# A change to a kernel

A Trainium2 kernel in raw Bass. Each change is traced through the code before it is run; then its result is given, and at the end why.

## The inputs

From the reference program:

~~~python
D_MODEL = 1024
BATCH = 1
SEQ = 256
DEPTH = 2
MLA_HEADS = 16
MLA_Q_RANK = 384
MLA_KV_RANK = 256
MLA_NOPE = 64
MLA_ROPE = 32
MLA_QK = MLA_NOPE + MLA_ROPE
MLA_V = 64
ROPE_THETA = 10000.0
Q_BLOCK = 128
GLA_HEADS = 4
GLA_DK = D_MODEL // 2 // GLA_HEADS
GLA_DV = D_MODEL // GLA_HEADS
GLA_GATE_RANK = 16
GLA_TAU = 16.0
GLA_CHUNK = 64
PEER_HEADS = 8
PEER_NKEYS = 128
PEER_EXPERTS = PEER_NKEYS * PEER_NKEYS
PEER_QDIM = 128
PEER_HALF = PEER_QDIM // 2
PEER_TOPK = 16
PEER_BLOCK = 128
NORM_EPS = 1e-6
N_MLA = (DEPTH + 1) // 2
N_GLA = DEPTH // 2
DEPTH_2 = 1
CHUNK = 64
D_CONV = 1024
CONV_WIDTH = 3
HEAD_DIM = 64
N_HEADS = 16
D_ATT = N_HEADS * HEAD_DIM
N_GROUPS = 4
EXPERTS_PER_GROUP = 8
N_EXPERTS = N_GROUPS * EXPERTS_PER_GROUP
TOP_K = 2
D_EXPERT = 512
MOE_BLOCK = 256
EPS = 1e-6
SPLITS = (D_CONV, D_CONV, D_CONV, D_ATT, D_ATT, D_ATT, N_HEADS, D_MODEL, D_MODEL)
D_IN_PROJ = sum(SPLITS)
_drawn_inputs = setup_inputs
def setup_inputs(seed=0):
    out = dict(first_inputs(seed))
    for name, value in second_inputs(seed + 1).items():
        if name != "x":
            out[name + "_2"] = value
    return out
def setup_inputs(seed=0):
    import zlib
    import numpy as np
    out = dict(_drawn_inputs(seed))
    spreads = {}
    factors = {'gla_b_g': 3.02, 'conv_b_2': 4.092, 'norm_final_g_2': 2.881}
    for name, (base, spread) in spreads.items():
        noise = np.random.default_rng([zlib.crc32(name.encode()), seed]).standard_normal(out[name].shape)
        drawn = base * np.exp(spread * noise) if base else spread * noise
        out[name] = __import__('jax').numpy.asarray(drawn.astype(out[name].dtype))
    for name, factor in factors.items():
        out[name] = (out[name] * factor).astype(out[name].dtype)
    return out
~~~

## The kernel

This version passes the check below. Parts that the changes do not touch are left out, as marked.

~~~python
import numpy as np
import concourse.bass as bass
from concourse import mybir
from contextlib import ExitStack
P = 128
S, D = 256, 1024
NT = S // P
KD = D // P
BANK = 512
EPS = 1e-6
NEG = -1e30
QR, KVR, ROPE, NOPE, DV = 384, 256, 32, 64, 64
H, QK = 16, NOPE + ROPE
HALF = ROPE // 2
GH, GDK, GDV, GR, CH = 4, 128, 256, 16, 64
TAU = 16.0
PH, PK, NKEYS = 8, 16, 128
# ... lines 18 to 20 left out
FH, FD = 16, 64
NG, EPG, NE, F = 4, 8, 32, 512
SLOTS = 32
ROUNDS = S // SLOTS
GANG = P // SLOTS
QUADS = NE // GANG
PLACES = 8
NW, PIECE = 5, 2048
RU, RV = 9, 9
# ... lines 30 to 37 left out
STAGES = BEFORE + [key for beside in BESIDE for key in beside] + AFTER
# ... lines 39 to 55 left out
def turned_jobs(t):
    return [f"oT{t}_0", f"oT{t}_1"]
def stage_jobs(stage, v):
# ... lines 59 to 69 left out
    if stage == "gla":
        return ["x0", "x1", "q", "k", "v0", "v1", "r0", "r1", "low", "gate", "kd", "at", "kv00", "kv01", "kv10",
                "kv11", "o0", "o1", "oT0", "oT1", "out0", "out1"]
    if stage == "mixa":
        return ["x00", "x01"]
    if stage == "mix":
        return (["v00", "v10", "x10", "x11", "v01", "v11"]
# ... lines 77 to 84 stand in the diff
    if kind == "dve":
        if stage == "mla":
            if v:
                return attention_order(1) + ["n1", "resid"]
            return (["xn", "cos_arg", "later_xn", "later_cos_arg", "lat", "qn", "kn", "later_lat"] + attention_order(0)
                    + ["n0", "later_qn", "later_kn", "resid"])
        if stage == "route":
            return (["xn", "shift0", "ready0"] if v == 0 else ["xn"]) + ["shift", "ready"]
        if stage == "gla":
            return ["xn", "abs", "b", "qd", "kd", "at", "state1", "on", "state2", "resid"]
        if stage == "mixa":
# ... lines 96 to 103 stand in the diff
        return ["exp0", "exp"] if v == 0 else ["exp"]
    if stage == "gla":
        return ["exp", "ln", "eb", "ekd"]
    if stage == "mixa":
# ... lines 108 to 114 stand in the diff
        for name in lists(*key):
            n += 1
            out[key + (name,)] = n
    return out
JOB = number(stage_jobs)
STEP = {kind: number(lambda s, v, kind=kind: stage_steps(kind, s, v)) for kind in ("dve", "act")}
# ... lines 121 to 136 left out
FIRST_HEADS = 2
# ... lines 138 to 153 left out
        for key in ([("route", 0)] if g == 0 else []) + beside:
# ... lines 155 to 163 left out
class Rows:
# ... lines 165 to 175 left out
        at = ROW_TARGET[job - 2]
        self.until(at + (ROW_TARGET[job - 1] - at) * i // n)
    def close(self, g):
        self.until((g + 1) * P + LAG + (1 if g < 3 else 0))
# ... lines 180 to 211 left out
PIECES = [(key, half) for key in STAGES for piece in stage_pieces(*key) for half in halves(*piece)]
def build(nc, a, out):
    f32, i32, u32 = mybir.dt.float32, mybir.dt.int32, mybir.dt.uint32
    ALU, ACT, AX = mybir.AluOpType, mybir.ActivationFunctionType, mybir.AxisListType
    X = AX.X
    ctx = ExitStack()
    with ctx:
        def sb(name, shape, dt=f32):
            return ctx.enter_context(nc.sbuf_tensor(name, shape, dt))
        def sem(name):
            return ctx.enter_context(nc.semaphore(name))
# ... lines 223 to 227 left out
        before = sb("before", [P, P])
# ... lines 229 to 242 left out
        small = sb("small", [P, 256])
        rows = sb("rows", [P, (RU + RV) * D + NW * PIECE])
        ring = rows[:, (RU + RV) * D:].rearrange("p (s n) -> p s n", s=NW)
# ... lines 246 to 248 left out
        work = sb("work", [P, 8960])
# ... lines 250 to 256 left out
        psum = ctx.enter_context(nc.psum_tensor("psum", [P, 8, BANK], f32))
        def carve(region, at, *shape):
            n = int(np.prod(shape))
            v = region[:, at:at + n]
            if len(shape) == 2:
                v = v.rearrange("p (a b) -> p a b", a=shape[0])
            if len(shape) == 3:
                v = v.rearrange("p (a b c) -> p a b c", a=shape[0], b=shape[1])
            return v
        xn = carve(work, 0, D)
# ... lines 267 to 313 left out
        x_v = carve(rows, 8192, NT, D)
# ... lines 315 to 318 left out
        x_gc, x_ga = x_cu, carve(kept, 0, KD, S)
        x_S, x_pT = (px[:, i, :].rearrange("p (a b) -> p a b", a=2) for i in range(2))
        x_bias = [carve(rows, 6144, H, P), carve(rows, 12288, H, S)]
# ... lines 322 to 327 stand in the diff
        e_P = carve(work, 5120, NT, P)
        e_Pw = carve(work, 5376, NT, P)
        e_PwT = carve(work, 5632, NT, P)
        e_silu = carve(kept, 4096, F)
        e_gain = px[:, 0, :]
        e_router = px[:, 1, 0:KD * (NG + NE)].rearrange("p (k n) -> p k n", k=KD)
# ... lines 334 to 336 left out
        e_lg = carve(work, 7680, NT, NG + NE)
        e_pg = carve(work, 7760, NT, 8)
        e_pe = carve(work, 7776, NT, EPG)
        e_oh = carve(work, 7792, NT, 8)
        e_A, e_W = carve(work, 7808, NT, NE), carve(work, 7872, NT, NE)
        e_rank = carve(work, 7936, 3, NE)
        e_iota = carve(work, 5888, S)
        e_top = carve(work, 8288, 2, 8)
        e_tmp = carve(work, 8304, 4, NE)
# ... lines 346 to 351 stand in the diff
        fin_gain = carve(kept, 5120, D)
        const_ready = sem("const_ready")
# ... lines 354 to 359 left out
        weights = [sem(f"weights{i}") for i in range(NW)]
        filled = sem("filled")
        emptied = sem("emptied")
        dve_step = sem("dve_step")
        act_step = sem("act_step")
        dve_link = sem("dve_link")
# ... lines 366 to 372 left out
        wgt_ready = sem("wgt_ready")
        diag_ready = sem("diag_ready")
# ... lines 375 to 380 stand in the diff
        e_X_read = sem("e_X_read")
        e_gu_filled = sem("e_gu_filled")
# ... lines 383 to 386 left out
        e_y_filled = sem("e_y_filled")
# ... lines 388 to 390 left out
        fin_ready = sem("fin_ready")
# ... lines 392 to 398 left out
        def job_bank(key, name):
            return psum[:, (JOB[key + (name,)] - 1) % NB, :]
        def piece_source(what, c0, n, k0, kn):
# ... lines 402 to 409 left out
                w = a["peer_w_query"][int(what[-1])]
            return w[k0 * P:(k0 + kn) * P, c0:c0 + n].rearrange("(k p) n -> p k n", p=P)
# ... lines 412 to 419 stand in the diff
        def e_matrix(odd, m, e):
            at = 3 * GANG * odd + GANG * m + e
            return e_place(at).rearrange("p (k n) -> p k n", k=F // P if m == 2 else KD)
        def e_here(eng, r, i, odd, m):
            for e in range(GANG):
# ... lines 425 to 430 stand in the diff
                return sp.dma_start(view[:, k0:k1, :], w[k0 * P:k1 * P, :].rearrange("(k p) n -> p k n", p=P))
            sp.dma_start(h[:, 0, :], a["x"][0:P, :]).then_inc(h_here[0], 16)
            sp.dma_start(px[:, 1, :], a["attn_norm_g"][0:1, :].to_broadcast([P, D])).then_inc(first_gain_here, 16)
            for i, (k0, k1) in enumerate(DOWN_PARTS):
                first_weight(p_down, a["mla_w_down"], k0, k1).then_inc(down_here[i], 16)
                if i == 0:
                    sp.dma_start(h[:, 1, :], a["x"][P:S, :]).then_inc(h_here[1], 16)
            for n, (key, (what, c0, cols, last, k0, kn)) in enumerate(PIECES):
                if key == ("mix", 0) and PIECES[n - 1][0] != key:
                    sp.wait_ge(u_used, NU)
                if n >= NW:
                    old_key, old = PIECES[n - NW]
                    sp.wait_ge(emptied, JOB[(("mix", 0) if old[0] == "mix_gain" else old_key) + (old[3],)])
                sp.dma_start(piece_view(n), piece_source(what, c0, cols, k0, kn)).then_inc(weights[n % NW], 16)
                if n == NW - 1:
                    for i in range(2):
# ... lines 447 to 484 stand in the diff
            sp.wait_ge(dve_step, STEP["dve"][("moe", 0, "keys")])
            most = sp.value_load(e_cnt_i[0:1, 0:1], min_val=0, max_val=S)
            def rounds_from(r):
                if r < ROUNDS:
                    with sp.If(most > r * SLOTS):
# ... lines 490 to 494 left out
            for t in range(NT):
                sp.wait_ge(fin_ready, 17 + t)
                sp.dma_start(out[t * P:(t + 1) * P, :], e_out[:, t, :]).then_inc(stored, 16)
            sp.wait_ge(stored, 16 * NT)
        @block.gpsimd
        def _(pool):
# ... lines 501 to 526 left out
            def fetch_u(n):
                g, r = n // P, n % P
                if n == 0:
                    pool.wait_ge(dve_step, STEP["dve"][("route", 0, "ready0")])
                if r == 0 and g or n == FIRST_HEADS * PK:
                    pool.wait_ge(dve_step, STEP["dve"][("route", g, "ready")])
# ... lines 533 to 551 left out
            pool.wait_ge(emptied, JOB[("mix", 0, "O1_7")])
            pool.iota(e_iota, [[1, S]], base=0, channel_multiplier=0, allow_small_or_imprecise_dtypes=True).then_inc(e_iota_ready, 1)
        @block.vector
        def _(dve):
            links = [0]
            def link(ins):
                links[0] += 1
                ins.then_inc(dve_link, 1)
                dve.wait_ge(dve_link, links[0])
            def V(name, key):
                dve.sem_inc(dve_step, 1)
                done_names.append(key + (name,))
# ... lines 564 to 566 left out
            def got(key, name):
                last_got[0] = JOB[key + (name,)]
                rows_done.upto(last_got[0] - 1)
                dve.wait_ge(emptied, last_got[0])
            def act_got(key, name, job):
                rows_done.upto(JOB[key + (job,)])
                dve.wait_ge(act_step, STEP["act"][key + (name,)])
            def part(i, n):
                rows_done.part(last_got[0], i, n)
            def rstd(col, n, count):
                s = small[:, col:col + n]
                link(V_.tensor_scalar(s, s, 1.0 / count, EPS, ALU.mult, ALU.add))
                inverse_root(s, n)
            def inverse_root(s, n):
# ... lines 581 to 591 stand in the diff
                rstd(0, 1, D)
                link(V_.scalar_tensor_tensor(dst, src, small[:, 0:1], gain, ALU.mult, ALU.mult))
            piece = [0]
            def gain_piece():
                n = next(i for i in range(piece[0], len(PIECES)) if "gain" in PIECES[i][1][0])
                piece[0] = n + 1
                dve.wait_ge(weights[n % NW], 16 * (n // NW + 1))
                return piece_view(n)
            def attend(key, t, Sb, scale, bias=None, divide_0_behind=None):
                w = (t + 1) * P
                for g in range(H // 2):
# ... lines 603 to 605 left out
                    if g >= 2:
                        dve.wait_ge(filled, JOB[key + (f"T{t}_{g - 2}",)])
                    dve.wait_ge(filled, JOB[key + (f"S{t}_{g}",)])
                    bank = job_bank(key, f"S{t}_{g}")[:, 0:2 * w].rearrange("p (a w) -> p a w", a=2)
# ... lines 610 to 616 left out
            def divide(key, t, o):
                got(key, f"O{t}_7")
                den = small[:, 128 + H * t:128 + H * (t + 1)]
# ... lines 620 to 642 left out
            def latents(lat, unread):
                for c, (o, n) in enumerate(((0, QR), (QR, KVR))):
                    last = V_.tensor_tensor_reduce(out=unread[:, o:o + n], in0=lat[:, o:o + n], in1=lat[:, o:o + n],
                                                   scale=1.0 / n, scalar=0.0, op0=ALU.mult, op1=ALU.add,
                                                   accum_out=small[:, 2 + c:3 + c])
# ... lines 648 to 653 left out
            def key_rope(t, lat):
# ... lines 655 to 660 left out
                x1, x2 = rope[:, 0:HALF], rope[:, HALF:]
# ... lines 662 to 857 left out
            def gla(t):
# ... lines 859 to 877 left out
                dve.wait_ge(act_step, STEP["act"][key + ("eb",)])
# ... lines 879 to 882 left out
                dve.wait_ge(act_step, STEP["act"][key + ("ekd",)])
# ... lines 884 to 924 left out
            def mix(v):
# ... lines 926 to 958 left out
                dve.wait_ge(act_step, STEP["act"][key + ("sig",)])
                link(V_.tensor_tensor(x_yc, x_yc, x_gc, ALU.mult))
                for i in range(4):
                    got(key, f"ya{i}")
                    cs = slice(2 * i, 2 * i + 2)
# ... lines 964 to 1055 stand in the diff
                    if not first:
                        dve.wait_ge(e_turned, 2 * n - 1)
                        dve.wait_ge(e_X_filled, 2 * n)
                    full = [P, NT, GANG, SLOTS]
                    cs = bass.ds(GANG * (2 * i + odd), GANG)
                    slot = e_iota[:, r * SLOTS:(r + 1) * SLOTS].unsqueeze(1).unsqueeze(1).to_broadcast(full)
# ... lines 1062 to 1067 stand in the diff
                    dve.wait_ge(e_silu_ready, n + 1)
                    dve.wait_ge(e_gu_filled, 2 * n + 2)
                    V_.tensor_tensor(e_act.rearrange("q (j p) -> q p j", p=P), e_silu.rearrange("q (p j) -> q p j", p=P),
# ... lines 1071 to 1077 left out
                def rounds_from(r):
                    if r < ROUNDS:
                        with dve.If(most > r * SLOTS):
# ... lines 1081 to 1083 left out
                            dve.wait_ge(e_added, QUADS * (r + 1))
                            rounds_from(r + 1)
                rounds_from(1)
                dve.wait_ge(e_added, QUADS)
# ... lines 1088 to 1092 left out
                dve.wait_ge(act_step, STEP["act"][key + ("square0",)])
                rstd(70, NT, D)
                dve.wait_ge(fin_ready, 16)
                for t in range(NT):
                    link(V_.scalar_tensor_tensor(e_out[:, t, :], h[:, t, :], small[:, 70 + t:71 + t], fin_gain, ALU.mult, ALU.mult))
                    dve.sem_inc(fin_ready, 1)
# ... lines 1099 to 1111 left out
        def _(act):
            A_ = nc.scalar
            done_jobs, done_steps, links = [], [], [0]
            def empty(key, name, *moves):
                act.wait_ge(filled, JOB[key + (name,)])
                for dst, src, func, scale, bias in moves:
                    last = A_.activation(dst, src, func, scale=scale, bias=bias) if bias is not None else \
                        A_.activation(dst, src, func, scale=scale)
                last.then_inc(emptied, 1)
                done_jobs.append(key + (name,))
                if name != "gate" and key != ("route", 0):
                    rows_done.upto(JOB[key + (name,)])
            def table_for(func):
                A_.activation(small[:, 200:201], ones[:, 0:1], func)
            def copy(key, name, dst, cols=None, scale=1.0, func=ACT.Copy, parts=P):
                src = job_bank(key, name)
                if cols is not None:
                    src = src[:, 0:cols]
                src = src[0:parts]
                n = len(dst.shape)
                if n == 3:
                    src = src.rearrange("p (a b) -> p a b", a=dst.shape[1])
                empty(key, name, (dst, src, func, scale, None))
            def seen(key, name):
                act.wait_ge(dve_step, STEP["dve"][key + (name,)])
            def A(name, key, last):
                last.then_inc(act_step, 1)
                done_steps.append(key + (name,))
            def link(ins):
                links[0] += 1
                ins.then_inc(act_link, 1)
                act.wait_ge(act_link, links[0])
# ... lines 1144 to 1260 left out
            def row(n):
# ... lines 1262 to 1267 left out
                if 0 <= n < NU:
# ... lines 1269 to 1275 left out
                    A_.activation(diag[:, at % DIAGS, :], ident[:], ACT.Copy, scale=wgt[:, n % P:n % P + 1]).then_inc(diag_ready, 1)
            rows_done = Rows(row)
            def gla(t):
# ... lines 1279 to 1293 left out
                act.wait_ge(act_step, STEP["act"][key + ("exp",)])
# ... lines 1295 to 1300 left out
                for hh in range(GH):
                    for c in range(2):
                        cs = slice(c * CH, (c + 1) * CH)
# ... lines 1304 to 1321 left out
            def mix(v):
# ... lines 1323 to 1340 left out
                act.wait_ge(act_step, STEP["act"][key + ("exp",)])
# ... lines 1342 to 1355 left out
                def between(t, g):
# ... lines 1357 to 1359 left out
                    elif name in ("yc0", "yc1"):
                        conv_out(int(name[2]))
                    elif name:
# ... lines 1363 to 1368 stand in the diff
                conv_out(2)
                for i in range(2):
# ... lines 1371 to 1394 stand in the diff
                    for q in range(2):
                        act.wait_ge(e_X_filled, 2 * n + q + 1)
                        A_.activation(e_xT[:, 4 * q:4 * q + 4, :], psum[:, 4 + q, :].rearrange("p (a b) -> p a b", a=4),
                                      ACT.Copy).then_inc(e_X_read, 1)
                    act.wait_ge(e_gu_filled, 2 * n + 1)
                    A_.activation(e_silu, psum[:, 6, :], ACT.Silu).then_inc(e_silu_ready, 1)
                    act.wait_ge(e_turned, 2 * n + 1)
                    A_.activation(e_PwT, psum[:, 4, 0:NT * P].rearrange("p (a b) -> p a b", a=NT), ACT.Copy).then_inc(e_turned_read, 1)
                    act.wait_ge(e_turned, 2 * n + 2)
                    A_.activation(e_actT, psum[:, 6, :].rearrange("p (a b) -> p a b", a=F // P), ACT.Copy).then_inc(e_turned_read, 1)
                    for c in range(2):
                        act.wait_ge(e_y_filled, 2 * n + c + 1)
                        A_.activation(e_y[:, c * BANK:(c + 1) * BANK], psum[:, 4 + c, :], ACT.Copy).then_inc(e_y_read, 1)
                act.wait_ge(dve_step, STEP["dve"][key + ("keys",)])
# ... lines 1409 to 1423 left out
            for dst, src in ((lat_gain[:, 0:QR], a["mla_g_q_lat"].to_broadcast([P, QR])),
# ... lines 1425 to 1434 left out
                act.dma_start(dst, src).then_inc(loaded, 16)
# ... lines 1436 to 1449 left out
        def _(pe):
            mm, tp = nc.tensor.matmul, nc.tensor.transpose
            done_jobs, piece = [], [0]
            def idle(n):
                for _ in range(n):
                    mm(psum[:, 7, 0:2 * P], ones[:], mask[:], start=True, stop=True)
            def seen(key, name):
                pe.wait_ge(dve_step, STEP["dve"][key + (name,)])
            def got(key, name):
                pe.wait_ge(emptied, JOB[key + (name,)])
            def open_bank(key, name):
                n = JOB[key + (name,)]
                if n > NB:
                    pe.wait_ge(emptied, n - NB)
                return job_bank(key, name)
            def close(key, name, last):
                last.then_inc(filled, 1)
                done_jobs.append(key + (name,))
                rows_done.upto(JOB[key + (name,)])
            class Weight:
# ... lines 1470 to 1479 left out
                def at(self, k):
                    n = next(n for n in reversed(self.parts) if PIECES[n][1][4] <= k)
                    if n not in self.here:
                        self.here.add(n)
                        pe.wait_ge(weights[n % NW], 16 * (n // NW + 1))
                    return piece_view(n)[:, k - PIECES[n][1][4], :]
            def transposes(key, name, sources):
                bank, at = open_bank(key, name), 0
                for s in sources:
                    parts, n = s.shape[1], s.shape[0]
                    last = tp(bank[0:parts, at:at + n], s, ident[0:n, 0:n])
                    at += n
                close(key, name, last)
            def chunks(x, i):
                return [x[:, c * P:(c + 1) * P] for c in range(4 * i, 4 * i + 4)]
            def project(key, name, lhs, rhs, kn, cols):
                bank = open_bank(key, name)
                for k in range(kn):
                    last = mm(bank[:, 0:cols], lhs(k), rhs(k), start=k == 0, stop=k == kn - 1)
                close(key, name, last)
# ... lines 1500 to 1679 left out
            def gla(t):
# ... lines 1681 to 1718 left out
                for i in range(2):
                    bank = open_bank(key, f"o{i}")
                    for e in range(2):
                        hh = 2 * i + e
                        for c in range(2):
                            cs = slice(c * CH, (c + 1) * CH)
                            dst = bank[cs, e * GDV:(e + 1) * GDV]
# ... lines 1726 to 1740 left out
            def mix(v):
# ... lines 1742 to 1774 left out
                w, bank = Weight(), open_bank(key, "f")
# ... lines 1776 to 1782 left out
                for i in range(H // 2):
                    bank = open_bank(key, f"fb{i}")
# ... lines 1785 to 1788 left out
                for t in range(NT):
                    def score(g, banks, w):
                        for e, hh in enumerate(heads_of(g)):
                            half = slice(hh % 2 * FD, (hh % 2 + 1) * FD)
# ... lines 1793 to 1799 left out
                conv_out(3)
                got(key, "oT1_1")
# ... lines 1802 to 1828 stand in the diff
                mm(bank[:, NE:2 * NE], ones[:], e_A[:, 0, :], start=True, stop=False)
                mm(bank[:, NE:2 * NE], before[:], e_A[:, 1, :], start=False, stop=True)
                mm(bank[:, 2 * NE:3 * NE], ones[:], e_A[:, 0, :], start=True, stop=False)
                close(key, "rank", mm(bank[:, 2 * NE:3 * NE], ones[:], e_A[:, 1, :], start=False, stop=True))
                got(key, "rank")
                def four(r, i, odd):
                    n = r * QUADS + 2 * i + odd
                    first = isinstance(n, int) and n == 0
# ... lines 1837 to 1843 stand in the diff
                                ch = 4 * q + c
                                last = mm(psum[:, 4 + q, c * P:(c + 1) * P], hn[:, t, ch * P:(ch + 1) * P], e_P[:, t, :],
                                          start=t == 0, stop=t == NT - 1)
                        last.then_inc(e_X_filled, 1)
                    for m in range(2):
                        e_here(pe, r, i, odd, m)
                        for k in range(KD):
                            if m == 0 and k % 4 == 0:
                                pe.wait_ge(e_X_read, 2 * n + k // 4 + 1)
                            for e in range(GANG):
                                cs = slice(e * SLOTS, (e + 1) * SLOTS)
# ... lines 1855 to 1860 stand in the diff
                    pe.wait_ge(e_act_ready, n + 1)
                    for j in range(F // P):
                        last = tp(psum[:, 6, j * P:(j + 1) * P], e_act[:, j * P:(j + 1) * P], ident[:])
# ... lines 1864 to 1872 stand in the diff
                                last = mm(psum[cs, 4 + c, :], e_actT[:, j, cs], e_matrix(odd, 2, e)[:, j, c * BANK:(c + 1) * BANK],
                                          start=j == 0, stop=j == F // P - 1)
                        last.then_inc(e_y_filled, 1)
# ... lines 1876 to 1904 left out
def kernel(**inputs):
# ... lines 1906 to 1910 left out
    def cols(v, k):
# ... lines 1912 to 1941 left out
~~~

## The check

Each version is built for the chip and then run in the instruction-level simulator with its race detector on. The run must end, and the outputs must be finite and agree with the reference within bounds. A version can fail by a data race, a semaphore race, a deadlock, NaN or inf, wrong values, a read of memory that it has not written, or a refusal by the build. The simulator fills memory that was never written with NaN and refuses most reads of bytes that still belong to an earlier tile. The race detector takes semaphore waits and drains, with what follows from them, as order. Queue order serves between TensorE's matmuls and transposes, except in the row-tile case below; on another engine it does not order a compute instruction's write after an earlier compute instruction's read, whatever the distance. It also counts as data races, when nothing orders them, two engines on one PSUM bank and 32-partition quadrant, reads included; two matmuls from different row tiles of one tiling mode into one bank and quadrant; and two Pool instructions in which different Q7 cores both read or both write the same 16 partitions, the cores being counted from each operand's start partition. A wait on an engine's compute instruction covers its earlier compute instructions. Most reads of SBUF or PSUM bytes last written under another tensor's name are refused, padding included.

## Change 1, to the kernel above

~~~diff
--- before.py
+++ after.py
@@ -77,8 +77,8 @@
                 + ["f"] + [f"{m}{i}" for m in ("cc", "cu", "cb", "q", "k") for i in range(4)]
                 + [f"fb{i}" for i in range(H // 2)]
                 + attention_jobs(0, BETWEEN[0]) + attention_jobs(1, BETWEEN[1])
-                + ["yc2"] + turned_jobs(1) + ["yc3"] + [f"ya{i}" for i in range(4)] + ["o00", "o10", "o01", "o11"])
-    return ["x00", "x01", "r0", "x10", "x11", "r1", "rank"]
+                + ["yc2"] + turned_jobs(1) + ["yc3"] + [f"ya{i}" for i in range(4)] + ["o00", "o10", "o01", "x00", "x01", "o11", "r0"])
+    return ["x10", "x11", "r1", "rank"]
 def attention_order(t):
     return [f"m{t}_{g}" for g in range(H // 2)]
 def stage_steps(kind, stage, v):
@@ -96,8 +96,9 @@
             return ["xn0"]
         if stage == "mix":
             return (["xn1", "abs", "cum", "convy", "bias"] + attention_order(0) + attention_order(1)[:4] + ["n0"]
-                    + attention_order(1)[4:] + ["n1"] + [f"m{i}" for i in range(4)] + ["resid0"])
-        return ["xn0", "resid1", "xn1", "gshift", "eshift", "picked", "keys", "sum0"]
+                    + attention_order(1)[4:] + ["n1"] + [f"m{i}" for i in range(4)]
+                    + ["router", "resid0", "rstd0", "xn0"])
+        return ["resid1", "rstd1", "picked", "shift", "xn1", "keys", "sum0"]
     if stage == "mla":
         return ([] if v else ["trig", "later_trig"]) + [f"e{v}_{g}" for g in range(H // 2)]
     if stage == "route":
@@ -108,7 +109,7 @@
         return []
     if stage == "mix":
         return ["exp", "ln"] + [f"e{t}_{g}" for t in range(2) for g in range(H // 2)] + ["sig"]
-    return ["gexp", "eexp", "square0"]
+    return ["exps", "square0"]
 def number(lists):
     out, n = {}, 0
     for key in STAGES:
@@ -322,6 +323,7 @@
         x_o = [carve(kept, 3328 + t * D, D) for t in range(NT)]
         x_xn = carve(kept, 2048, D)
         x_yc, x_ya = x_cc, x_xT
+        x_out = [carve(work, 6144, D), carve(work, 4096, D)]
         hn = carve(work, 0, NT, D)
         e_xT = carve(work, 2048, KD, P)
         e_X = carve(work, 3072, 2, D)
@@ -346,6 +348,9 @@
         e_gtop = carve(work, 8432, NT, 8)
         e_gval = carve(work, 8448, NT, 1)
         e_le = carve(work, 8456, NT * NG, EPG).rearrange("p (t g) e -> p t g e", t=NT)
+        e_rgain = small[:, 208:208 + KD]
+        e_rstd = small[:, 216:216 + NT]
+        e_key = carve(work, 8192, NT, NE)
         e_cnt = sb("e_cnt", [P, 2])
         e_cnt_i = sb("e_cnt_i", [P, 2], i32)
         e_out = carve(work, 3072, NT, D)
@@ -375,6 +380,7 @@
         experts_added = sem("experts_added")
         e_given = sem("e_given")
         e_w = [sem(f"e_w{i}") for i in range(PLACES)]
+        e_half = sem("e_half")
         e_P_made = sem("e_P_made")
         e_P_ready = sem("e_P_ready")
         e_X_filled = sem("e_X_filled")
@@ -412,8 +418,10 @@
         def piece_view(n):
             _, (what, c0, cols, _, _, kn) = PIECES[n]
             if "gain" in what:
-                return ring[:, n % NW, 0:D]
-            return ring[:, n % NW, 0:kn * cols].rearrange("p (k n) -> p k n", k=kn)
+                return ring[:, slot_of(n), 0:D]
+            return ring[:, slot_of(n), 0:kn * cols].rearrange("p (k n) -> p k n", k=kn)
+        def slot_of(n):
+            return (n - len(PIECES)) % NW
         def e_place(at):
             return (rows[:, 12288:16384], rows[:, 16384:20480], rows[:, 4096:8192], kept[:, 0:4096],
                     rows[:, 20480:24576], rows[:, 24576:28672], rows[:, 0:4096], rows[:, 8192:12288])[at % PLACES]
@@ -425,6 +433,11 @@
                 at = 3 * GANG * odd + GANG * m + e
                 half = r * QUADS // 2 + i
                 eng.wait_ge(e_w[at % PLACES], 16 * (3 * half + at // PLACES + 1))
+        def load_matrix(eng, i, odd, m, e, cs=slice(0, None), here=None):
+            w = (a["w_e_gate_2"], a["w_e_up_2"], a["w_e_down_2"])[m]
+            src = w[bass.ds(GANG * (2 * i + odd) + e, 1), :, :].rearrange("e (p k) n -> p (e k) n", p=P)
+            at = 3 * GANG * odd + GANG * m + e
+            eng.dma_start(e_matrix(odd, m, e)[:, :, cs], src[:, :, cs]).then_inc(here or e_w[at % PLACES], 16)
         @block.sync
         def _(sp):
             def first_weight(view, w, k0, k1):
@@ -447,38 +460,38 @@
                         first_weight(p_out, a["mla_w_o"], i * KD // 2, (i + 1) * KD // 2).then_inc(out_here[i], 16)
             sp.wait_ge(emptied, JOB[("mix", 0, "O1_7")])
             sp.dma_start(e_gain, a["norm_ffn_g_2"].to_broadcast([P, D])).then_inc(e_given, 16)
-            sp.dma_start(e_router, a["w_router"].rearrange("(p k) n -> p k n", p=P)).then_inc(e_given, 16)
+            sp.dma_start(e_router, a["w_router"].rearrange("(k p) n -> p k n", p=P)).then_inc(e_given, 16)
+            sp.dma_start(e_rgain.unsqueeze(2), a["norm_ffn_g_2"].rearrange("o (k p) -> p k o", p=P), allow_slow_non_contiguous=True).then_inc(e_given, 16)
             def first_free(at):
-                if at in (2, 3):
+                if at == 7:
                     sp.wait_ge(dve_step, STEP["dve"][("mix", 0, "m3")])
-                elif at == 7:
-                    sp.wait_ge(dve_step, STEP["dve"][("moe", 0, "resid1")])
                 elif at == 6:
                     sp.wait_ge(emptied, JOB[("mix", 0, "o11")])
-                elif at:
-                    turns = {1: (0,), 4: (1, 2), 5: (3, 4)}[at]
-                    ends = [max(n for n in range(len(PIECES)) if n % NW == s) for s in turns]
+                else:
+                    turns = {4: (1, 2), 5: (3, 4)}[at]
+                    ends = [max(n for n in range(len(PIECES)) if slot_of(n) == s) for s in turns]
                     sp.wait_ge(emptied, max(JOB[("mix", 0, PIECES[n][1][3])] for n in ends))
             def load_four(r, i, odd):
                 n = r * QUADS + 2 * i + odd
-                begin = isinstance(n, int) and n == 0
-                for m in range(3):
+                last_four = isinstance(n, int) and n == QUADS - 1
+                if isinstance(n, int) and n == 0:
+                    for e in (3, 0, 1, 2):
+                        first_free(GANG + e)
+                        load_matrix(sp, i, odd, 1, e)
+                    sp.dma_start(fin_gain, a["norm_final_g_2"].to_broadcast([P, D])).then_inc(fin_ready, 16)
+                else:
+                    sp.wait_ge(e_gu_filled, 2 * n)
                     for e in range(GANG):
-                        if begin and m < 2:
-                            first_free(GANG * m + e)
-                        elif e == 0:
-                            if m == 0:
-                                sp.wait_ge(e_gu_filled, 2 * n)
-                            elif m == 1:
-                                sp.wait_ge(e_y_filled, 2 * n)
-                            else:
-                                sp.wait_ge(e_gu_filled, 2 * n + 1)
-                        w = (a["w_e_gate_2"], a["w_e_up_2"], a["w_e_down_2"])[m]
-                        src = w[bass.ds(GANG * (2 * i + odd) + e, 1), :, :].rearrange("e (p k) n -> p (e k) n", p=P)
-                        at = 3 * GANG * odd + GANG * m + e
-                        sp.dma_start(e_matrix(odd, m, e), src).then_inc(e_w[at % PLACES], 16)
-                    if begin and m == 1:
-                        sp.dma_start(fin_gain, a["norm_final_g_2"].to_broadcast([P, D])).then_inc(fin_ready, 16)
+                        load_matrix(sp, i, odd, 0, e)
+                    sp.wait_ge(e_y_filled, 2 * n)
+                    for e in range(GANG):
+                        load_matrix(sp, i, odd, 1, e)
+                sp.wait_ge(e_gu_filled, 2 * n + 1)
+                if last_four:
+                    for e in range(GANG):
+                        load_matrix(sp, i, odd, 2, e, slice(0, BANK), e_half)
+                for e in range(GANG):
+                    load_matrix(sp, i, odd, 2, e, slice(BANK if last_four else 0, None))
             for i in range(QUADS // 2):
                 for odd in range(2):
                     load_four(0, i, odd)
@@ -581,11 +594,10 @@
                 y, half = small[:, 80:80 + n], small[:, 100:100 + n]
                 link(V_.tensor_scalar(half.bitcast(i32), s.bitcast(i32), 1, None, ALU.logical_shift_right))
                 link(V_.tensor_scalar(y.bitcast(i32), half.bitcast(i32), -1.0, float(0x5f3759df), ALU.mult, ALU.add))
-                for _ in range(3):
+                for i in range(3):
                     link(V_.scalar_tensor_tensor(half, y, -0.5, y, ALU.mult, ALU.mult))
                     link(V_.tensor_tensor(half, half, s, ALU.mult))
-                    link(V_.scalar_tensor_tensor(y, half, 1.5, y, ALU.add, ALU.mult))
-                link(V_.tensor_copy(s, y))
+                    link(V_.scalar_tensor_tensor(s if i == 2 else y, half, 1.5, y, ALU.add, ALU.mult))
             def norm(src, dst, gain):
                 link(V_.tensor_tensor_reduce(out=dst, in0=src, in1=src, scale=1.0, scalar=0.0, op0=ALU.mult,
                                              op1=ALU.add, accum_out=small[:, 0:1]))
@@ -964,92 +976,93 @@
                     link(V_.tensor_tensor(x_ya[:, cs, :], x_ya[:, cs, :], x_ga[:, cs, :], ALU.mult))
                     link(V_.tensor_tensor(x_yc[:, cs, :], x_yc[:, cs, :], x_ya[:, cs, :], ALU.add))
                     V(f"m{i}", key)
+                link(V_.memset(e_pg, -3e38))
+                dve.wait_ge(e_given, 48)
+                link(V_.tensor_tensor(e_router, e_router, e_rgain.unsqueeze(2).to_broadcast([P, KD, NG + NE]), ALU.mult))
+                V("router", key)
                 got(key, "o10")
-                link(V_.tensor_tensor(h[:, 0, :], h[:, 0, :], x_v[:, 0, :], ALU.add))
+                link(V_.tensor_tensor(h[:, 0, :], h[:, 0, :], x_out[0], ALU.add))
                 V("resid0", key)
+                inverse_rms(0)
+                V("rstd0", key)
+                normed(0)
+                V("xn0", key)
+            def inverse_rms(t):
+                link(V_.tensor_tensor_reduce(out=hn[:, t, :], in0=h[:, t, :], in1=h[:, t, :], scale=1.0, scalar=0.0,
+                                             op0=ALU.mult, op1=ALU.add, accum_out=e_rstd[:, t:t + 1]))
+                rstd(216 + t, 1, D)
+            def normed(t):
+                link(V_.scalar_tensor_tensor(hn[:, t, :].rearrange("q (k p) -> q p k", k=KD),
+                                             h[:, t, :].rearrange("q (p k) -> q p k", k=KD), e_rstd[:, t:t + 1],
+                                             e_gain.rearrange("q (p k) -> q p k", k=KD), ALU.mult, ALU.mult))
             def x_nf_():
                 return x_xn[0:FH, 0:S]
             def moe(v):
                 key = ("moe", 0)
-                link(V_.memset(e_pg, -1.0))
-                dve.wait_ge(e_given, 32)
-                for t in range(NT):
-                    if t:
-                        got(("mix", 0), "o11")
-                        link(V_.tensor_tensor(h[:, 1, :], h[:, 1, :], x_v[:, 1, :], ALU.add))
-                        V("resid1", key)
-                    norm(h[:, t, :].rearrange("q (p k) -> q p k", k=KD), hn[:, t, :].rearrange("q (k p) -> q p k", k=KD),
-                         e_gain.rearrange("q (p k) -> q p k", k=KD))
-                    V(f"xn{t}", key)
+                for i in range(2):
+                    cs = slice(i * BANK, (i + 1) * BANK)
+                    got(("mix", 0), f"o{i}1")
+                    link(V_.tensor_tensor(h[:, 1, cs], h[:, 1, cs], x_out[1][:, cs], ALU.add))
+                V("resid1", key)
+                inverse_rms(1)
+                V("rstd1", key)
                 got(key, "r1")
-                lg = e_lg[:, :, 0:NG]
-                g4 = e_pg[:, :, 0:NG]
-                mx, den = small[:, 60:62], small[:, 62:64]
-                link(V_.tensor_reduce(mx, lg, X, ALU.max))
-                link(V_.tensor_tensor(g4, lg, mx.unsqueeze(2).to_broadcast([P, NT, NG]), ALU.subtract))
-                V("gshift", key)
-                act_got(key, "gexp", "r1")
-                link(V_.tensor_reduce(den, g4, X, ALU.add))
-                link(V_.reciprocal(den, den))
-                link(V_.tensor_tensor(g4, g4, den.unsqueeze(2).to_broadcast([P, NT, NG]), ALU.mult))
                 le = e_lg[:, :, NG:].rearrange("p t (g e) -> p t g e", g=NG)
                 iota8 = iota16[:, 0:8].unsqueeze(1).to_broadcast([P, NT, 8])
                 at = e_tmp[:, 0, 0:16].bitcast(u32).rearrange("p (t e) -> p t e", t=NT)
                 atf = e_tmp[:, 0, 16:32].rearrange("p (t e) -> p t e", t=NT)
                 def each(col):
                     return col.to_broadcast([P, NT, 8])
-                for t in range(NT):
-                    last = V_.max(e_gtop[:, t, :], e_pg[:, t, :])
-                link(last)
-                V_.tensor_copy(e_gval, e_gtop[:, :, 0:1])
-                for t in range(NT):
-                    last = V_.max_index(at[:, t, :], e_gtop[:, t, :], e_pg[:, t, :])
-                link(last)
-                link(V_.tensor_copy(atf[:, :, 0:1], at[:, :, 0:1]))
+                def greatest(top, src):
+                    for t in range(NT):
+                        last = V_.max(top[:, t, :], src[:, t, :])
+                    link(last)
+                    for t in range(NT):
+                        last = V_.max_index(at[:, t, :], top[:, t, :], src[:, t, :])
+                    link(last)
+                    link(V_.tensor_copy(atf[:, :, 0:2], at[:, :, 0:2]))
+                greatest(e_gtop, e_pg)
                 link(V_.tensor_tensor(e_oh, iota8, each(atf[:, :, 0:1]), ALU.is_equal))
                 oh = e_oh[:, :, 0:NG]
                 link(V_.tensor_tensor(e_le, le, oh.unsqueeze(3).to_broadcast([P, NT, NG, EPG]), ALU.mult))
                 link(V_.tensor_reduce(e_pe, e_le.rearrange("p t g e -> p t e g"), X, ALU.add))
-                link(V_.tensor_reduce(mx, e_pe, X, ALU.max))
-                link(V_.tensor_tensor(e_pe, e_pe, mx.unsqueeze(2).to_broadcast([P, NT, EPG]), ALU.subtract))
-                V("eshift", key)
-                act_got(key, "eexp", "r1")
-                link(V_.tensor_reduce(den, e_pe, X, ALU.add))
-                link(V_.reciprocal(den, den))
-                link(V_.tensor_tensor(e_pe, e_pe, den.unsqueeze(2).to_broadcast([P, NT, EPG]), ALU.mult))
-                for t in range(NT):
-                    last = V_.max(e_top[:, t, :], e_pe[:, t, :])
-                link(last)
-                for t in range(NT):
-                    last = V_.max_index(at[:, t, :], e_top[:, t, :], e_pe[:, t, :])
-                link(last)
-                link(V_.tensor_copy(atf[:, :, 0:2], at[:, :, 0:2]))
-                sm = small[:, 64:66].unsqueeze(2)
-                link(V_.tensor_tensor(sm, e_top[:, :, 0:1], e_top[:, :, 1:2], ALU.add))
-                link(V_.reciprocal(sm, sm))
-                link(V_.tensor_tensor(sm, sm, e_gval, ALU.mult))
-                link(V_.tensor_tensor(e_top[:, :, 0:2], e_top[:, :, 0:2], sm.to_broadcast([P, NT, 2]), ALU.mult))
+                greatest(e_top, e_pe)
                 a8, x8, w8, y8 = (e_tmp[:, 1 + i // 2, 16 * (i % 2):16 * (i % 2) + 16].rearrange("p (t e) -> p t e", t=NT) for i in range(4))
                 V_.tensor_tensor(a8, iota8, each(atf[:, :, 0:1]), ALU.is_equal)
                 link(V_.tensor_tensor(x8, iota8, each(atf[:, :, 1:2]), ALU.is_equal))
-                V_.tensor_tensor(w8, a8, each(e_top[:, :, 0:1]), ALU.mult)
-                link(V_.tensor_tensor(y8, x8, each(e_top[:, :, 1:2]), ALU.mult))
-                V_.tensor_tensor(a8, a8, x8, ALU.add)
-                link(V_.tensor_tensor(w8, w8, y8, ALU.add))
-                full = [P, NT, NG, EPG]
-                for dst, x in ((e_A, a8), (e_W, w8)):
-                    last = V_.tensor_tensor(dst.rearrange("p t (g e) -> p t g e", g=NG), x.unsqueeze(2).to_broadcast(full),
-                                            oh.unsqueeze(3).to_broadcast(full), ALU.mult)
-                link(last)
+                link(V_.tensor_tensor(w8, a8, x8, ALU.add))
+                def in_group(dst, x):
+                    full = [P, NT, NG, EPG]
+                    link(V_.tensor_tensor(dst.rearrange("p t (g e) -> p t g e", g=NG), x.unsqueeze(2).to_broadcast(full),
+                                          oh.unsqueeze(3).to_broadcast(full), ALU.mult))
+                in_group(e_A, w8)
                 V("picked", key)
-                got(key, "rank")
-                rk = e_rank[:, 0:NT, :]
-                tmp = e_tmp[:, 0:NT, :]
-                link(V_.tensor_scalar(tmp, e_A, -1000.0, 1000.0, ALU.mult, ALU.add))
-                link(V_.tensor_tensor(rk, rk, tmp, ALU.add))
-                link(V_.tensor_reduce(e_cnt[:, 0:1], e_rank[:, NT, :], X, ALU.max))
-                link(V_.tensor_copy(e_cnt_i[:, 0:1], e_cnt[:, 0:1]))
-                V("keys", key)
+                g4, e2 = e_pg[:, :, 0:NG], e_top[:, :, 0:2]
+                V_.tensor_tensor(g4, g4, e_gtop[:, :, 0:1].to_broadcast([P, NT, NG]), ALU.subtract)
+                link(V_.tensor_tensor(e2[:, :, 1:2], e2[:, :, 1:2], e2[:, :, 0:1], ALU.subtract))
+                V("shift", key)
+                link(V_.tensor_scalar(e_key, e_A, -1000.0, 1000.0, ALU.mult, ALU.add))
+                normed(1)
+                V("xn1", key)
+                dve.wait_ge(filled, JOB[key + ("rank",)])
+                ranks = job_bank(key, "rank")
+                rk = e_key
+                link(V_.tensor_tensor(rk, ranks[:, 0:NT * NE].rearrange("p (t e) -> p t e", t=NT), rk, ALU.add))
+                def counts_and_weights():
+                    link(V_.tensor_reduce(e_cnt[:, 0:1], ranks[:, NT * NE:(NT + 1) * NE], X, ALU.max))
+                    link(V_.tensor_copy(e_cnt_i[:, 0:1], e_cnt[:, 0:1]))
+                    V("keys", key)
+                    dve.wait_ge(act_step, STEP["act"][key + ("exps",)])
+                    den, sm = small[:, 62:64], small[:, 64:66]
+                    V_.tensor_scalar(sm, e2[:, :, 1:2].rearrange("p t o -> p (t o)"), 1.0, None, ALU.add)
+                    link(V_.tensor_reduce(den, g4, X, ALU.add))
+                    link(V_.tensor_tensor(sm, sm, den, ALU.mult))
+                    link(V_.reciprocal(sm, sm))
+                    V_.tensor_tensor(a8, a8, each(sm.unsqueeze(2)), ALU.mult)
+                    link(V_.tensor_tensor(sm, sm, e2[:, :, 1:2].rearrange("p t o -> p (t o)"), ALU.mult))
+                    link(V_.tensor_tensor(x8, x8, each(sm.unsqueeze(2)), ALU.mult))
+                    link(V_.tensor_tensor(w8, a8, x8, ALU.add))
+                    in_group(e_W, w8)
                 def four(r, i, odd):
                     n = r * QUADS + 2 * i + odd
                     first = isinstance(n, int) and n == 0
@@ -1062,6 +1075,8 @@
                     pick = e_P.rearrange("p t (e s) -> p t e s", e=GANG)
                     made = V_.tensor_tensor(pick, slot, rk[:, :, cs].unsqueeze(3).to_broadcast(full), ALU.is_equal)
                     made.then_inc(e_P_made, 1)
+                    if first:
+                        counts_and_weights()
                     dve.wait_ge(e_P_made, n + 1)
                     V_.tensor_tensor(e_Pw.rearrange("p t (e s) -> p t e s", e=GANG), pick,
                                      e_W[:, :, cs].unsqueeze(3).to_broadcast(full), ALU.mult).then_inc(e_P_ready, 1)
@@ -1363,6 +1378,7 @@
                         quarter(name[:2], int(name[2]), x_gc if name[:2] == "gc" else x_ga)
                 for t in range(NT):
                     attend(key, t, x_S, x_pT, x_o[t], lambda g: between(t, g))
+                load_matrix(act, 0, 0, 0, 0)
                 act.wait_ge(emptied, JOB[key + ("ga3",)])
                 A_.activation(x_gc, x_gc, ACT.Sigmoid)
                 A("sig", key, A_.activation(x_ga, x_ga, ACT.Sigmoid))
@@ -1371,24 +1387,33 @@
                     turned(1, i)
                 conv_out(3)
                 four("ya", x_ya)
-                for t in range(NT):
-                    for i in range(2):
-                        copy(key, f"o{i}{t}", x_v[:, t, i * BANK:(i + 1) * BANK])
+                seen(key, "m3")
+                for e in range(1, GANG):
+                    load_matrix(act, 0, 0, 0, e)
+                def out(i, t):
+                    copy(key, f"o{i}{t}", x_out[t][:, i * BANK:(i + 1) * BANK])
+                out(0, 0)
+                out(1, 0)
+                out(0, 1)
+                turned_tokens(key, 0)
+                table_for(ACT.Exp)
+                out(1, 1)
+                logits(key, 0)
+            def turned_tokens(key, t):
+                for i in range(2):
+                    copy(key, f"x{t}{i}", e_X[:, t, :].rearrange("p (k n) -> p k n", k=KD)[:, 4 * i:4 * i + 4, :])
+            def logits(key, t):
+                act.wait_ge(dve_step, STEP["dve"][(("mix", 0), ("moe", 0))[t] + (f"rstd{t}",)])
+                bank = job_bank(key, f"r{t}")
+                empty(key, f"r{t}", (e_pg[:, t, 0:NG], bank[:, 0:NG], ACT.Copy, e_rstd[:, t:t + 1], None),
+                      (e_lg[:, t, :], bank[:, 0:NG + NE], ACT.Copy, e_rstd[:, t:t + 1], None))
             def moe(v):
                 key = ("moe", 0)
-                for t in range(NT):
-                    if t:
-                        act.wait_ge(filled, JOB[key + ("x10",)])
-                    for i in range(2):
-                        copy(key, f"x{t}{i}", e_X[:, t, :].rearrange("p (k n) -> p k n", k=KD)[:, 4 * i:4 * i + 4, :])
-                    copy(key, f"r{t}", e_lg[:, t, :], NG + NE)
-                    if t == 0:
-                        table_for(ACT.Exp)
-                seen(key, "gshift")
-                g4, e8 = e_pg[:, :, 0:NG], e_pe
-                A("gexp", key, A_.activation(g4, g4, ACT.Exp))
-                seen(key, "eshift")
-                A("eexp", key, A_.activation(e8, e8, ACT.Exp))
+                turned_tokens(key, 1)
+                logits(key, 1)
+                seen(key, "shift")
+                A_.activation(e_pg[:, :, 0:NG], e_pg[:, :, 0:NG], ACT.Exp)
+                A("exps", key, A_.activation(e_top[:, :, 1:2], e_top[:, :, 1:2], ACT.Exp))
                 copy(key, "rank", e_rank, 3 * NE)
                 def four(r, i, odd):
                     n = r * QUADS + 2 * i + odd
@@ -1802,27 +1827,32 @@
                 for i in range(4):
                     quarter_T("ya", i, x_oT)
                 ws = [Weight(), Weight()]
-                for t in range(NT):
-                    for i, w in enumerate(ws):
-                        bank = open_bank(key, f"o{i}{t}")
-                        for k in range(KD):
-                            if k % 2 == 0 and t == i == 0:
-                                seen(key, f"m{k // 2}")
-                            last = mm(bank, x_yc[:, k, t * P:(t + 1) * P], w.at(k), start=k == 0, stop=k == KD - 1)
-                        close(key, f"o{i}{t}", last)
+                def out(i, t):
+                    bank = open_bank(key, f"o{i}{t}")
+                    for k in range(KD):
+                        if k % 2 == 0 and t == i == 0:
+                            seen(key, f"m{k // 2}")
+                        last = mm(bank, x_yc[:, k, t * P:(t + 1) * P], ws[i].at(k), start=k == 0, stop=k == KD - 1)
+                    close(key, f"o{i}{t}", last)
+                out(0, 0)
+                out(1, 0)
+                out(0, 1)
+                seen(key, "resid0")
+                for i in range(2):
+                    transposes(key, f"x0{i}", chunks(h[:, 0, :], i))
+                out(1, 1)
+                logits(key, 0)
+            def logits(key, t):
+                got(key, f"x{t}1")
+                x = e_X[:, t, :].rearrange("p (k n) -> p k n", k=KD)
+                project(key, f"r{t}", lambda k: x[:, k, :], lambda k: e_router[:, k, :], KD, NG + NE)
             def moe(v):
                 key = ("moe", 0)
-                pe.wait_ge(e_given, 32)
-                for t in range(NT):
-                    if t == 1:
-                        idle(9)
-                    seen(key, f"xn{t}")
-                    for i in range(2):
-                        transposes(key, f"x{t}{i}", chunks(hn[:, t, :], i))
-                    got(key, f"x{t}1")
-                    x = e_X[:, t, :].rearrange("p (k n) -> p k n", k=KD)
-                    project(key, f"r{t}", lambda k: x[:, k, :], lambda k: e_router[:, k, :], KD, NG + NE)
-                idle(16)
+                seen(key, "resid1")
+                for i in range(2):
+                    transposes(key, f"x1{i}", chunks(h[:, 1, :], i))
+                logits(key, 1)
+                idle(6)
                 seen(key, "picked")
                 bank = open_bank(key, "rank")
                 mm(bank[:, 0:NE], before[:], e_A[:, 0, :], start=True, stop=True)
@@ -1837,7 +1867,7 @@
                     last_four = isinstance(n, int) and n == QUADS - 1
                     if first:
                         idle(4)
-                    pe.wait_ge(e_P_ready, n + 1)
+                    pe.wait_ge(e_P_made, n + 1)
                     for q in range(2):
                         for c in range(4):
                             for t in range(NT):
@@ -1855,6 +1885,7 @@
                                 last = mm(psum[cs, 6 + m, :], e_xT[:, k, cs], e_matrix(odd, m, e)[:, k, :],
                                           start=k == 0, stop=k == KD - 1)
                         last.then_inc(e_gu_filled, 1)
+                    pe.wait_ge(e_P_ready, n + 1)
                     for t in range(NT):
                         last = tp(psum[:, 4, t * P:(t + 1) * P], e_Pw[:, t, :], ident[:])
                     last.then_inc(e_turned, 1)
@@ -1864,9 +1895,12 @@
                     last.then_inc(e_turned, 1)
                     pe.wait_ge(e_turned_read, 2 * n + 2)
                     if last_four:
-                        idle(18)
-                    e_here(pe, r, i, odd, 2)
+                        pe.wait_ge(e_half, 16 * GANG)
+                    else:
+                        e_here(pe, r, i, odd, 2)
                     for c in range(2):
+                        if last_four and c == 1:
+                            e_here(pe, r, i, odd, 2)
                         for j in range(F // P):
                             for e in range(GANG):
                                 cs = slice(e * SLOTS, (e + 1) * SLOTS)
~~~

### Trace

1. Hunks in order.
- Job lists: `x00`, `x01`, `r0` move into mix; moe keeps `x10, x11, r1, rank`.
- Step lists: mix gains `router, resid0, rstd0, xn0`; moe has `resid1, rstd1, picked, shift, xn1, keys, sum0`; ACT has `exps, square0`.
- Views: `x_out` (work 6144 and 4096), `e_rgain` (small 208:216), `e_rstd` (216:218), `e_key` (work 8192:8256), semaphore `e_half`.
- Ring: the slot becomes `slot_of(n) = (n - len(PIECES)) % NW`.
- Loads: `load_matrix`; ACT loads the first gate matrices, SP the rest; the last down matrices come in halves.
- `inverse_root` writes `s` in its last trip.
- DVE: the router gain is folded in, routing is rewritten, ranks are read straight from PSUM, and weights move behind the first pick.
- ACT: `out`, `turned_tokens`, scaled `logits`, one pair of exps; `copy(key, "rank", e_rank, 3 * NE)` stays.
- PE: reordered outputs, transposes of raw `h`, and waits moved to `e_P_made` and `e_half`.

2. Do the three engines agree with the lists? PE closes o00, o10, o01, x00, x01, o11, r0, then x10, x11, r1, rank. ACT empties out(0,0), out(1,0), out(0,1), x00, x01, out(1,1), r0, then x10, x11, r1, rank. Both equal the list. DVE steps run m3, router, resid0, rstd0, xn0, then resid1, rstd1, picked, shift, xn1, keys. These match as well.

3. Can the new chain stall? DVE resid0 needs o10 emptied, which ACT does without a later DVE step. PE then passes `seen(key, "resid0")`, transposes, and runs out(1,1). ACT logits 0 needs rstd0, which needs only resid0. resid1 needs o01 and o11 emptied, and ACT empties o11 before logits. No cycle appears in the printed lines.

4. Are router and gain consistent? The router is now `(k p)`, and `chunks(h[:, 0, :], i)` gives feature 128c+p, the same order. `e_rgain.unsqueeze(2)` is [128, 8, 1], as is the rearranged source. `e_given` receives 3 × 16 = 48 and DVE waits for 48. PE reads `e_router` after resid0, a later step than router. The scale by `e_rstd` then restores the normed logits. Values agree.

5. Buffers. `x_out[1]` is work 4096:5120, exactly `e_X[:, 1, :]`. ACT writes e_X[1] after x10 is filled, PE fills it after `seen(key, "resid1")`, and resid1 is the last read of `x_out[1]`. That is ordered. `e_X[:, 0]` (work 3072:4096) is now written before o11's matmuls end, and those read `x_yc`. Its carve is left out; the wait on o11 for place 6 (rows 0:4096) suggests it is not in work.

6. Ring. The last five pieces get slots 0 to 4. Pieces n and n-5 still share slot and semaphore. Place 1 (rows 16384:20480) includes slot 0 (18432:20480), and ACT loads it after m3. If the two output weights have two pieces each, slot 0 last held a piece read by ya3, and m3 follows ya3. Places 4 and 5 still wait through `first_free`. The piece list itself is left out.

7. Expert loads. For the last four, each down matrix has its left 512 columns on `e_half` (4 × 16 = 64 = `16 * GANG`) and its right columns on `e_w`, which keeps its one increment per place. PE uses the left half at c = 0 and waits for `e_w` at c = 1. The counts hold.

8. Routing arithmetic. With g4 shifted by its maximum, group probability is 1/den. With e = exp(second - first), the weights are 1/((1+e)·den) and e/((1+e)·den). The rewritten lines produce those. The padding -3e38 loses every maximum and stays finite.

9. Order inside those DVE lines. The first pair, `V_.tensor_scalar(sm, ...)` and `link(V_.tensor_reduce(den, g4, X, ALU.add))`, ends in a wait that covers both. Then:
`V_.tensor_tensor(a8, a8, each(sm.unsqueeze(2)), ALU.mult)`
`link(V_.tensor_tensor(sm, sm, e2[:, :, 1:2]..., ALU.mult))`
Does anything separate the read of `sm` (small 64:66) from the next write of it? The link waits after issuing the write, not before. The first instruction carries no increment and no wait follows it. The check says that queue order on an engine other than TensorE does not order a write after an earlier read. This is a write-after-read data race on DVE.

10. The rank bank. PE closes rank and raises `filled`. DVE does `dve.wait_ge(filled, JOB[key + ("rank",)])` and reads `ranks[:, 0:NT * NE]` on all 128 partitions, then `ranks[:, NT * NE:(NT + 1) * NE]` for the count. On ACT, `seen(key, "shift")` precedes two exps, then `copy(key, "rank", e_rank, 3 * NE)` waits only for the same `filled` and reads 96 columns of that bank. Is there an edge between them? ACT's last DVE wait is shift, before DVE's PSUM reads. DVE's later wait on `exps` comes after both reads and covers only the instructions before ACT's copy. Neither direction is ordered. The Trainium skill's page "PSUM — Partial Sum Buffer" counts ScalarE and VectorE reads of one bank and quadrant as a collision, and the check includes reads. This is a second data race, met earlier in program order than step 9's.

11. Does PE then overwrite the bank too early? `got(key, "rank")` needs only ACT's copy, but the first expert matmuls wait for `e_P_made`, which follows the DVE add. The count read comes after `made`, so it might also meet PE writes if the rank bank is 4 or 5; NB is left out, so this stays open. `idle(4)` writes bank 7 only.

12. Remaining: `e_key` at work 8192:8256 lies beyond e_rank's end at 8032 and before e_top at 8288. In `inverse_root`, the last trip reads `half` and `y` and writes `s` after a linked read of `s`. Both stand.

13. Weighing: no build refusal, deadlock or wrong formula shows in the printed lines. Two unordered pairs do: the ACT copy against DVE's direct reads of the rank bank, and the overwrite of `sm` right behind its unlinked read. Neither depends on a left-out line or a lucky schedule for being unordered. The forecast is a data race, with the rank bank first.

Verdict before the run: it fails with a data race (chance of passing: 3 in 100).

### Result

The version failed with a data race.

~~~text
PsumBankConflict: PSUM bank conflict (core 0): DVE READ(psum) and the earlier Activation READ(psum) both use PSUM bank 1, partitions 0-31, and nothing orders them: the earlier instruction is Activation instruction #964 and engine DVE is only synchronized with Activation instructions through #961.
Prior Instruction I-11508 : ACT Activation wait:S[filled]>=290 out=[dt.float32@work_set+7936:[[8960, 128], [1, 96]]] in=[dt.float32@psum_set+512:[[4096, 128], [1, 96]], 0, 1, 0] func=ActivationFunctionType.Copy  update:S[emptied]++1
Current Instruction I-8919 : DVE TensorTensor wait:S[filled]>=290 out=[dt.float32@work_set+8192:[[8960, 128], [1, 64]]] in=[dt.float32@psum_set+512:[[4096, 128], [1, 64]], dt.float32@work_set+8192:[[8960, 128], [1, 64]]] op=AluOpType.add  update:S[dve_link]++1
~~~

## Trying a fix

Step 10 found it: Activation #964 copies bank 1 while DVE's add reads it, both behind `filled` at 290, with DVE synchronized only through #961. Making the copy wait for `keys` orders both direct reads before it and before PE's `got`. Step 9's `sm` overwrite needs a link.

~~~diff
--- before.py
+++ after.py
@@ -1059,5 +1059,5 @@
                     link(V_.tensor_tensor(sm, sm, den, ALU.mult))
                     link(V_.reciprocal(sm, sm))
-                    V_.tensor_tensor(a8, a8, each(sm.unsqueeze(2)), ALU.mult)
+                    link(V_.tensor_tensor(a8, a8, each(sm.unsqueeze(2)), ALU.mult))
                     link(V_.tensor_tensor(sm, sm, e2[:, :, 1:2].rearrange("p t o -> p (t o)"), ALU.mult))
                     link(V_.tensor_tensor(x8, x8, each(sm.unsqueeze(2)), ALU.mult))
@@ -1415,4 +1415,5 @@
                 A_.activation(e_pg[:, :, 0:NG], e_pg[:, :, 0:NG], ACT.Exp)
                 A("exps", key, A_.activation(e_top[:, :, 1:2], e_top[:, :, 1:2], ACT.Exp))
+                seen(key, "keys")
                 copy(key, "rank", e_rank, 3 * NE)
                 def four(r, i, odd):
~~~

`keys` follows both linked PSUM reads and needs only `filled`, not `exps` or `emptied`, so the ACT copy closes the bank race without a cycle. PE then reaches the expert matmuls after both reads. The added link separates the read of `sm` from its overwrite and shifts no fixed count. The remaining risk is a fault hidden behind the first, in the early expert loads, the half loads or buffers whose views are left out. Chance of passing: 80 in 100.

The patched version passed the check.

The run confirms that the two edits together pass; the link on the `a8` multiply was not tested alone, and the patched version was not run on a chip. The patch cures the fault and keeps the direct reads. It gives up overlap: PE's `got(key, "rank")` now also waits for the count. DVE could instead wait for `emptied` and read `e_rank`. "needs only `filled`" is false: `got(key, "r1")` before `keys` waits for `emptied`. ACT empties `r1` before it waits for `keys`, so no cycle follows.

## Why change 1 failed

The deciding rule stands in the check, in the message and on the page "PSUM — Partial Sum Buffer": two engines on one bank and quadrant need an order, reads included. Before the change DVE ran `got(key, "rank")`, which waits for `emptied`, and read `e_rank` in SBUF, so ACT was the bank's only reader.

A chip can be harmed too. The PSUM page measured ScalarE-read with VectorE-read overlapping on one bank and quadrant: it raised `PSUM_COLLISION` and mostly returned wrong data. Whether these two reads would overlap in time on a chip was not run.

The trace in hindsight. The forecast was right. Step 10 decided it and ranked this pair first. One detail is false: step 1 lists `resid0` among the steps that mix gains, but mix had it before the change; nothing in the forecast rests on it.

Step 9's second fault has no message of its own; the patched version links the `a8` multiply, so it does not have it. That it would be reported alone is likely, not run.

Step 11's doubt is settled: the message puts rank in bank 1, and PE's first expert matmuls write banks 4 and 5. Step 5 on `x_yc` and step 6 on the piece count rested on left-out lines or a guess; the patched version leaves those parts as they were and passes.

To carry over. When a change lets a second engine read a PSUM bank directly, check that the old evacuating copy, where it touches the same bank and quadrant, is gone or ordered with the new read. A shared wait on the producer orders neither reader against the other.
